# Third weight difference of each Strassen set moved from the Vector engine to GpSimd, with its own semaphore and a later second difference

A Trainium2 kernel in raw Bass, reviewed for correctness before it was run.

## The reference

~~~python
import math
import jax, jax.numpy as jnp
from jax import lax
import numpy as np
D_MODEL = 4096
BATCH = 1
SEQ = 256
DEPTH = 1
MIX_WIDTH = D_MODEL
BRANCH_WIDTH = MIX_WIDTH // 4
HEAD_DIM = 128
N_FOX_HEADS = BRANCH_WIDTH // HEAD_DIM
N_SB_HEADS = BRANCH_WIDTH // HEAD_DIM
SSM_GROUP = 16
N_SSM_GROUPS = BRANCH_WIDTH // SSM_GROUP
SSM_STATE = 64
LRU_BLOCKS = 16
LRU_BLOCK = BRANCH_WIDTH // LRU_BLOCKS
CONV_WIDTH = 4
LRU_C = 8.0
Q_BLOCK = 128
RMS_EPS = 1e-6
N_IN = 12 * BRANCH_WIDTH + N_FOX_HEADS
kernel_name = "hybrid_fox_sb_s5_rglru_parallel"
def rmsnorm(x, g):
    xf = x.astype(jnp.float32)
    y = xf * lax.rsqrt(jnp.mean(xf * xf, axis=-1, keepdims=True) + RMS_EPS)
    return (y * g.astype(jnp.float32)).astype(x.dtype)
def _split_heads(t, n_heads):
    b, l, _ = t.shape
    return t.reshape(b, l, n_heads, HEAD_DIM).transpose(0, 2, 1, 3)
def _merge_heads(t):
    b, h, l, d = t.shape
    return t.transpose(0, 2, 1, 3).reshape(b, l, h * d)
def _to_blocks(t):
    b, h, l = t.shape[:3]
    t = t.reshape((b, h, l // Q_BLOCK, Q_BLOCK) + t.shape[3:])
    return jnp.moveaxis(t, 2, 0)
def forgetting_attention(q, k, v, log_f):
    b, h, l, d = q.shape
    nb = l // Q_BLOCK
    cum_f = jnp.cumsum(log_f, axis=-1)
    k_pos = jnp.arange(l)
    scale = d ** -0.5
    def one_block(args):
        q_blk, f_blk, bi = args
        q_pos = bi * Q_BLOCK + jnp.arange(Q_BLOCK)
        s = jnp.einsum('bhqd,bhkd->bhqk', q_blk, k).astype(jnp.float32) * scale
        s = s + f_blk[..., :, None] - cum_f[..., None, :]
        mask = k_pos[None, :] <= q_pos[:, None]
        p = jax.nn.softmax(jnp.where(mask, s, -jnp.inf), axis=-1)
        return jnp.einsum('bhqk,bhkd->bhqd', p.astype(v.dtype), v)
    out = lax.map(one_block, (_to_blocks(q), _to_blocks(cum_f), jnp.arange(nb)))
    return jnp.moveaxis(out, 0, 2).reshape(b, h, l, d)
def stick_breaking_attention(q, k, v):
    b, h, l, d = q.shape
    nb = l // Q_BLOCK
    k_pos = jnp.arange(l)
    scale = d ** -0.5
    def one_block(args):
        q_blk, bi = args
        q_pos = bi * Q_BLOCK + jnp.arange(Q_BLOCK)
        z = jnp.einsum('bhqd,bhkd->bhqk', q_blk, k).astype(jnp.float32) * scale
        mask = k_pos[None, :] < q_pos[:, None]
        log_keep = jnp.where(mask, jax.nn.log_sigmoid(-z), 0.0)
        after = lax.cumsum(log_keep, axis=3, reverse=True) - log_keep
        w = jnp.where(mask, jnp.exp(jax.nn.log_sigmoid(z) + after), 0.0)
        return jnp.einsum('bhqk,bhkd->bhqd', w.astype(v.dtype), v)
    out = lax.map(one_block, (_to_blocks(q), jnp.arange(nb)))
    return jnp.moveaxis(out, 0, 2).reshape(b, h, l, d)
def _linear_scan(a, bx):
    def combine(left, right):
        a_l, b_l = left
        a_r, b_r = right
        return a_r * a_l, a_r * b_l + b_r
    _, hs = lax.associative_scan(combine, (a, bx), axis=1)
    return hs
def s5_mixer(u, a_re, a_im, log_dt, b_re, b_im, c_re, c_im, d_skip, w_glu, b_glu):
    bsz, l, w = u.shape
    uf = u.astype(jnp.float32).reshape(bsz, l, N_SSM_GROUPS, SSM_GROUP)
    dt = jnp.exp(log_dt.astype(jnp.float32))[:, None]
    lam = lax.complex(a_re.astype(jnp.float32), a_im.astype(jnp.float32))
    lam_bar = jnp.exp(lam * dt)
    b_c = lax.complex(b_re.astype(jnp.float32), b_im.astype(jnp.float32))
    b_bar = ((lam_bar - 1.0) / lam)[..., None] * b_c
    bu = jnp.einsum('gph,blgh->blgp', b_bar, uf.astype(jnp.complex64))
    states = _linear_scan(jnp.broadcast_to(lam_bar, bu.shape), bu)
    c_c = lax.complex(c_re.astype(jnp.float32), c_im.astype(jnp.float32))
    y = jnp.einsum('ghp,blgp->blgh', c_c, states).real
    y = y + d_skip.astype(jnp.float32).reshape(N_SSM_GROUPS, SSM_GROUP) * uf
    y = jax.nn.gelu(y.reshape(bsz, l, w))
    y = y * jax.nn.sigmoid(y @ w_glu.astype(jnp.float32) + b_glu.astype(jnp.float32))
    return y.astype(u.dtype)
def rglru_mixer(xb, conv_w, conv_b, w_r, b_r, w_i, b_i, lam):
    bsz, l, w = xb.shape
    xc = lax.conv_general_dilated(
        xb, conv_w[:, None, :], window_strides=(1,), padding=[(CONV_WIDTH - 1, 0)],
        dimension_numbers=('NWC', 'WIO', 'NWC'), feature_group_count=w) + conv_b
    xf = xc.astype(jnp.float32)
    xblk = xf.reshape(bsz, l, LRU_BLOCKS, LRU_BLOCK)
    r = jax.nn.sigmoid(jnp.einsum('blni,nio->blno', xblk, w_r.astype(jnp.float32)).reshape(bsz, l, w)
                       + b_r.astype(jnp.float32))
    i = jax.nn.sigmoid(jnp.einsum('blni,nio->blno', xblk, w_i.astype(jnp.float32)).reshape(bsz, l, w)
                       + b_i.astype(jnp.float32))
    log_a = LRU_C * r * jax.nn.log_sigmoid(lam.astype(jnp.float32))
    a = jnp.exp(log_a)
    bx = jnp.sqrt(-jnp.expm1(2.0 * log_a)) * (i * xf)
    return _linear_scan(a, bx).astype(xb.dtype)
def hybrid_layer(h, g_pre, w_in, b_forget, ssm_a_re, ssm_a_im, ssm_log_dt, ssm_b_re, ssm_b_im,
                 ssm_c_re, ssm_c_im, ssm_d, w_glu, b_glu, conv_w, conv_b, w_rgate, b_rgate,
                 w_igate, b_igate, lru_lambda, w_out, g_post):
    bw = BRANCH_WIDTH
    u = rmsnorm(h, g_pre)
    p = u @ w_in
    sizes = [bw] * 4 + [N_FOX_HEADS] + [bw] * 4 + [bw] * 2 + [bw] * 2
    (fq, fk, fv, fgate, f_logit, sq, sk, sv, sgate,
     su, ssm_gate, lx, lru_gate) = jnp.split(p, np.cumsum(sizes)[:-1].tolist(), axis=-1)
    log_f = jax.nn.log_sigmoid(f_logit.astype(jnp.float32) + b_forget.astype(jnp.float32))
    o_fox = forgetting_attention(_split_heads(fq, N_FOX_HEADS), _split_heads(fk, N_FOX_HEADS),
                                 _split_heads(fv, N_FOX_HEADS), log_f.transpose(0, 2, 1))
    o_fox = _merge_heads(o_fox) * jax.nn.silu(fgate)
    o_sb = stick_breaking_attention(_split_heads(sq, N_SB_HEADS), _split_heads(sk, N_SB_HEADS),
                                    _split_heads(sv, N_SB_HEADS))
    o_sb = _merge_heads(o_sb) * jax.nn.silu(sgate)
    o_ssm = s5_mixer(su, ssm_a_re, ssm_a_im, ssm_log_dt, ssm_b_re, ssm_b_im, ssm_c_re, ssm_c_im,
                     ssm_d, w_glu, b_glu) * jax.nn.silu(ssm_gate)
    o_lru = rglru_mixer(lx, conv_w, conv_b, w_rgate, b_rgate, w_igate, b_igate,
                        lru_lambda) * jax.nn.silu(lru_gate)
    mixed = jnp.concatenate([o_fox, o_sb, o_ssm, o_lru], axis=-1) @ w_out
    return h + rmsnorm(mixed, g_post)
def setup_inputs(seed: int = 0) -> dict:
    key = jax.random.key(seed)
    ks = jax.random.split(key, 24)
    f32 = jnp.float32
    bw, g, pst, hg = BRANCH_WIDTH, N_SSM_GROUPS, SSM_STATE, SSM_GROUP
    nrm = lambda k, shape, s: jax.random.normal(k, shape, f32) * s
    x = jax.random.normal(ks[0], (BATCH, SEQ, D_MODEL), f32)
    g_pre = 1.0 + nrm(ks[1], (DEPTH, D_MODEL), 0.02)
    w_in = nrm(ks[2], (DEPTH, D_MODEL, N_IN), D_MODEL ** -0.5)
    b_forget = jax.random.uniform(ks[3], (DEPTH, N_FOX_HEADS), f32, 1.0, 6.0)
    ssm_a_re = -0.5 + nrm(ks[4], (DEPTH, g, pst), 0.01)
    ssm_a_im = math.pi * jnp.arange(pst, dtype=f32) + nrm(ks[5], (DEPTH, g, pst), 0.01)
    ssm_log_dt = jax.random.uniform(ks[6], (DEPTH, g), f32, math.log(1e-3), math.log(1e-1))
    ssm_b_re = nrm(ks[7], (DEPTH, g, pst, hg), (2 * hg) ** -0.5)
    ssm_b_im = nrm(ks[8], (DEPTH, g, pst, hg), (2 * hg) ** -0.5)
    ssm_c_re = nrm(ks[9], (DEPTH, g, hg, pst), (2 * pst) ** -0.5)
    ssm_c_im = nrm(ks[10], (DEPTH, g, hg, pst), (2 * pst) ** -0.5)
    ssm_d = nrm(ks[11], (DEPTH, bw), 1.0)
    w_glu = nrm(ks[12], (DEPTH, bw, bw), bw ** -0.5)
    b_glu = nrm(ks[13], (DEPTH, bw), 0.02)
    conv_w = nrm(ks[14], (DEPTH, CONV_WIDTH, bw), CONV_WIDTH ** -0.5)
    conv_b = nrm(ks[15], (DEPTH, bw), 0.02)
    w_rgate = nrm(ks[16], (DEPTH, LRU_BLOCKS, LRU_BLOCK, LRU_BLOCK), LRU_BLOCK ** -0.5)
    b_rgate = nrm(ks[17], (DEPTH, bw), 0.1)
    w_igate = nrm(ks[18], (DEPTH, LRU_BLOCKS, LRU_BLOCK, LRU_BLOCK), LRU_BLOCK ** -0.5)
    b_igate = nrm(ks[19], (DEPTH, bw), 0.1)
    a_c = jax.random.uniform(ks[20], (DEPTH, bw), f32, 0.9, 0.999)
    s = a_c ** (1.0 / LRU_C)
    lru_lambda = jnp.log(s) - jnp.log1p(-s)
    w_out = nrm(ks[21], (DEPTH, MIX_WIDTH, D_MODEL), MIX_WIDTH ** -0.5)
    g_post = 1.0 + nrm(ks[22], (DEPTH, D_MODEL), 0.02)
    return {"x": x, "g_pre": g_pre, "w_in": w_in, "b_forget": b_forget,
            "ssm_a_re": ssm_a_re, "ssm_a_im": ssm_a_im, "ssm_log_dt": ssm_log_dt,
            "ssm_b_re": ssm_b_re, "ssm_b_im": ssm_b_im, "ssm_c_re": ssm_c_re, "ssm_c_im": ssm_c_im,
            "ssm_d": ssm_d, "w_glu": w_glu, "b_glu": b_glu, "conv_w": conv_w, "conv_b": conv_b,
            "w_rgate": w_rgate, "b_rgate": b_rgate, "w_igate": w_igate, "b_igate": b_igate,
            "lru_lambda": lru_lambda, "w_out": w_out, "g_post": g_post}
def reference(x, g_pre, w_in, b_forget, ssm_a_re, ssm_a_im, ssm_log_dt, ssm_b_re, ssm_b_im,
              ssm_c_re, ssm_c_im, ssm_d, w_glu, b_glu, conv_w, conv_b, w_rgate, b_rgate,
              w_igate, b_igate, lru_lambda, w_out, g_post):
    h = x
    for layer in range(DEPTH):
        h = hybrid_layer(h, g_pre[layer], w_in[layer], b_forget[layer], ssm_a_re[layer],
                         ssm_a_im[layer], ssm_log_dt[layer], ssm_b_re[layer], ssm_b_im[layer],
                         ssm_c_re[layer], ssm_c_im[layer], ssm_d[layer], w_glu[layer], b_glu[layer],
                         conv_w[layer], conv_b[layer], w_rgate[layer], b_rgate[layer],
                         w_igate[layer], b_igate[layer], lru_lambda[layer], w_out[layer],
                         g_post[layer])
    return h
_drawn_inputs = setup_inputs
def setup_inputs(seed=0):
    import zlib
    import numpy as np
    out = dict(_drawn_inputs(seed))
    spreads = {}
    factors = {'ssm_a_re': 64.0,
     'ssm_a_im': 31.504,
     'ssm_log_dt': 32.024,
     'ssm_b_re': 44.536,
     'ssm_b_im': 44.48,
     'ssm_c_re': 44.76,
     'ssm_c_im': 45.24,
     'b_glu': 8.0,
     'b_rgate': 6.531,
     'b_igate': 3.875,
     'g_post': 11.743}
    for name, (base, spread) in spreads.items():
        noise = np.random.default_rng([zlib.crc32(name.encode()), seed]).standard_normal(out[name].shape)
        drawn = base * np.exp(spread * noise) if base else spread * noise
        out[name] = __import__('jax').numpy.asarray(drawn.astype(out[name].dtype))
    for name, factor in factors.items():
        out[name] = (out[name] * factor).astype(out[name].dtype)
    return out
~~~

## The kernel before

This version passed the check below.

Parts that the change does not touch are left out, as marked.

~~~python
import math
from contextlib import ExitStack
import concourse.bass as bass
from concourse import mybir
F32 = mybir.dt.float32
F32R = mybir.dt.float32r
BF16 = mybir.dt.bfloat16
ACT = mybir.ActivationFunctionType
ALU = mybir.AluOpType
AX = mybir.AxisListType
P = 128
D = 4096
T = 256
TT = T // P
NK = D // P
BW = D // 4
FT = BW // P
BLK = 512
JB = BLK // P
KC = 2
CH = NK // KC
CW = KC * BLK
RING = 4
LEAD = RING - 1
STATE, HG = 64, 16
SJ = 4
N_IN_BLOCKS = 24
N_OUT_BLOCKS = D // BLK
N_BLOCKS = N_IN_BLOCKS + N_OUT_BLOCKS
B_SRC, B_QK, B_V, B_G1, B_G2, B_OUT = 0, 4, 12, 16, 20, 24
GLU_B = B_V + 1
GLU_CH = FT
EPS = 1e-6
QK_SCALE = float(P) ** -0.25
LRU_C = 8.0
ROUND = 1.5 * 2.0 ** 23
TWO_PI = 6.283185
# ... lines 38 to 40 left out
NEG = -1.0e30
SSM0, LRU0, FOX0, SB0, KEY0 = 0, FT, 2 * FT, 3 * FT, 4 * FT
PC = {}
# ... lines 44 to 48 left out
NPAR = _at
TAP0, CONV_B, B_R, B_I, LOG_A, B_GLU = 0, 4, 5, 6, 7, 8
N_PAIRS = 3
SETS = NK // (2 * KC)
S_SETS = (0, 2, 4, 6)
COMB_SETS = (0, 2, 4, 6)
PAIR_RING = RING + 1
S_OPS, N_OPS = 7, 4
B11, B22, T1, B21, T3, T2, T4 = range(S_OPS)
SET0 = [sum(S_OPS if n in S_SETS else N_OPS for n in range(t)) for t in range(SETS + 1)]
PAIR_OPS = SET0[SETS]
N_PAIR_OPS = N_PAIRS * PAIR_OPS
OPS0 = B_OUT * CH + GLU_CH + CH
RAW0 = (B_OUT * CH + GLU_CH + CH) // RING
OUT_LAST = N_OUT_BLOCKS - 1
# ... lines 64 to 71 left out
def hybrid_trunk(nc, x, par, bt, ct, wfg, wglu, wri, gpost, wall, out):
    ctx = ExitStack()
    with ctx:
        def sb(name, shape, dt=F32):
            return ctx.enter_context(nc.sbuf_tensor(name, shape, dt))
        def sem(name):
            return ctx.enter_context(nc.semaphore(name))
# ... lines 79 to 82 left out
        with nc.sbuf_tensor("br_r", [P, 6 * FT, T], F32R) as br_r:
            pass
        br = sb("br", [P, 6 * FT, T])
        with nc.sbuf_tensor("y_vals", [P, TT, 2 * BW], F32R) as y_vals:
            pass
        vals = sb("vals", [P, TT, 2 * BW])
        with nc.sbuf_tensor("w_hi_last", [P, CW], F32R) as cross_r:
            pass
        cross = sb("cross", [P, JB, T])
        with nc.sbuf_tensor("scr_r", [P, D + CW], F32R) as scr_r:
# ... lines 93 to 99 left out
        neg_rows = nc.dram_tensor("neg_f_rows", (FT, T), F32, kind="Internal").ap()
# ... lines 101 to 104 left out
        main = ctx.enter_context(nc.psum_tensor("main", [P, 4, BLK], F32))
        side = ctx.enter_context(nc.psum_tensor("side", [P, 4, BLK], F32))
# ... lines 107 to 112 left out
        PE_COLS = len(pe_banks) * BLK
# ... lines 114 to 127 left out
        def out_slot(c):
            return ((N_PAIR_OPS + RING) % PAIR_RING + c) % RING
        def raw_at(t, j):
            return w_raw[:, j, :] if t % 2 == 0 else raw_two[j]
        def comb(t, j):
# ... lines 133 to 190 left out
        HW, QW = D // 2, D // 4
# ... lines 192 to 199 left out
        w_used = sem("w_used")
        tm_done = sem("tm_done")
        bank_free = sem("bank_free")
        t_done, t_free = sem("t_done"), sem("t_free")
        squared, rms_act, rms_dve = sem("squared"), sem("rms_act"), sem("rms_dve")
        xt_done, u_hi, u_lo = sem("xt_done"), sem("u_hi"), sem("u_lo")
        consts, const_steps = sem("consts"), sem("const_steps")
        pa, pd = sem("pa"), sem("pd")
        wf_zero, wf_ready, u_ready = sem("wf_zero"), sem("wf_ready"), sem("u_ready")
        fl_mm, fl_act, fl_dve = sem("fl_mm"), sem("fl_act"), sem("fl_dve")
        bt_in, ct_in, p5_ready, su_ready = sem("bt_in"), sem("ct_in"), sem("p5_ready"), sem("su_ready")
        s5_ang, s5_frac, s5_trig, s5_cosd = sem("s5_ang"), sem("s5_frac"), sem("s5_trig"), sem("s5_cosd")
        s5_cq, s5_cprime = sem("s5_cq"), sem("s5_cprime")
        s5_bmm, s5_cmm, s5_dve, s5_done, side_free = (sem(n) for n in
                                                      ("s5_bmm", "s5_cmm", "s5_dve", "s5_done", "side_free"))
        gelu_done, wr_in = sem("gelu_done"), sem("wr_in")
        y_hi, y_lo = sem("y_hi"), sem("y_lo")
        lru_v, lru_mm, lru_act, lru_done = sem("lru_v"), sem("lru_mm"), sem("lru_act"), sem("lru_done")
        glu_act, glu_free, glu_sig, glu_applied = (sem(n) for n in ("glu_act", "glu_free", "glu_sig", "glu_applied"))
        lf_ready, qs_ready, vs_ready = sem("lf_ready"), sem("qs_ready"), sem("vs_ready")
        dec_mm, neg_f_out, neg_f_in, bias_copy, bias_ready, at_biased = (sem(n) for n in (
            "dec_mm", "neg_f_out", "neg_f_in", "bias_copy", "bias_ready", "at_biased"))
        at_scores, at_max, at_exp, at_inv, at_norm = (sem(n) for n in
                                                      ("at_scores", "at_max", "at_exp", "at_inv", "at_norm"))
        at_tr, at_ptd, at_out, at_o = sem("at_tr"), sem("at_ptd"), sem("at_out"), sem("at_o")
        sb_act, sb_dve = sem("sb_act"), sem("sb_dve")
        mix_hi, mix_lo = sem("mix_hi"), sem("mix_lo")
        comb_sum, comb_hi, comb_lo = sem("comb_sum"), sem("comb_hi"), sem("comb_lo")
        weighed = sem("weighed")
        raw_x = [sem(f"raw_x{n}") for n in range(RING)]
        t_sum, p1_out, s_sum, c_sum = sem("t_sum"), sem("p1_out"), sem("s_sum"), sem("c_sum")
        g_in, xl_in = sem("g_in"), [sem("xl_in0"), sem("xl_in1")]
        o_sq, o_ss = sem("o_sq"), sem("o_ss")
        fin_act, fin_dve, fin_sum, stored = (sem(n) for n in ("fin_act", "fin_dve", "fin_sum", "stored"))
        fin_base, fin_diag, fin_pe, fin_row = (sem(n) for n in ("fin_base", "fin_diag", "fin_pe", "fin_row"))
        N_CONST = 8
        T_AT, S5_T_AT = 1, 4
        LAST = RING + 1
        FOX_AT, SB_AT = (T_AT, 6, 11), (T_AT, 7, 13)
        LRU_AT = (1, 8)
        MIX_AT, MIX_LATE = (4, 5, 6, 7, 10, 11, 12, 13, 15), 3
        PAR_BLOCK = 2
        COMB_AT, COMB_LATE = {4: 0, 7: 1, 10: 2}, SET0[3]
        FL_AT, FL_BLOCK = (2, 3, 4, 5, 6, 8, 10, 11), 2
        SPLIT = [2, 3, 4, 5] + [c + LEAD for c in range(4, CH + 1)]
        Y_AT = (9, 11, 13)
        TURN_AT, TRIG_AT = (CH - 2, 0, 3, 6), (0, 1, 4, 7)
        V_READ = B_G1 * TT
        IN_FREE = N_IN_BLOCKS * TT
        T_GATE = B_V
        block = ctx.enter_context(nc.Block())
        @block.sync
        def _(sp):
            def load_x(n):
                for a in range(TT):
                    sp.dma_start(x_rows[:, a, n * BLK:(n + 1) * BLK],
                                 x[a * P:(a + 1) * P, n * BLK:(n + 1) * BLK]).then_inc(x_in[n], 16)
            def load(b, c):
                sp.dma_start(w_raw[:, c % RING, :],
                             wall[bass.ds(b, 1), :, c * CW:(c + 1) * CW].rearrange("b p n -> (b p) n")
                             ).then_inc(raw_in[c % RING], 16)
            load_x(0)
            sp.dma_start(w_raw[:, 0, 0:BLK], wall[0, :, 0:BLK]).then_inc(raw_half, 16)
            sp.dma_start(w_raw[:, 0, BLK:CW], wall[0, :, BLK:CW]).then_inc(raw_in[0], 16)
            load(0, 1)
            load_x(1)
# ... lines 266 to 269 left out
            for c in range(CH):
                sp.wait_ge(lo_ready, c + 1)
                load((c + RING) // CH, (c + RING) % CH)
                if 4 <= c + 3 < D // BLK:
                    load_x(c + 3)
            def load_glu(f):
                sp.dma_start(w_raw[:, f % RING, :], wglu[f:f + 1, :, :].rearrange("f p n -> (f p) n")
                             ).then_inc(raw_in[f % RING], 16)
            with sp.Fori(1, GLU_B - 1) as b:
                for c in range(CH):
                    sp.wait_ge(lo_ready, b * CH + c + 1)
                    load(b + (c + RING) // CH, (c + RING) % CH)
            for c in range(CH + GLU_CH):
                sp.wait_ge(lo_ready, (GLU_B - 1) * CH + c + 1)
                n = c + RING
                if n < CH:
# ... lines 286 to 290 left out
            with sp.Fori(GLU_B, B_OUT) as b:
                for c in range(CH):
                    sp.wait_ge(lo_ready, b * CH + (GLU_CH + c + 1))
                    load(b + (c + RING) // CH, (c + RING) % CH)
            for c in range(CH - RING):
                sp.wait_ge(lo_ready, B_OUT * CH + (GLU_CH + c + 1))
                load(B_OUT, c + RING)
            def load_set(p, t):
                for j in (0, 1, 2, 3) if p == 0 and t == 0 else (2, 3, 0, 1) if t == SETS - 1 else (0, 2, 3, 1):
                    if t >= 2:
                        sp.wait_ge(lo_ready, OPS0 + p * PAIR_OPS + raw_last_op(t - 2, j) + 1)
                    elif p > 0:
                        sp.wait_ge(lo_ready, OPS0 + (p - 1) * PAIR_OPS + raw_last_op(t + SETS - 2, j) + 1)
                    elif t == 0:
                        sp.wait_ge(lo_ready, OPS0 - RING + j + 1)
                    else:
                        sp.wait_ge(at_o, 2 * FT)
                        sp.wait_ge(t_free, T_GATE + B_OUT - B_G1)
                        sp.wait_ge(comb_lo, 4 * len(COMB_AT))
                    b, c = B_OUT + 1 + 2 * p + j // KC, 2 * t + j % 2
                    sp.dma_start(raw_at(t, j), wall[b, :, c * CW:(c + 1) * CW]
                                 ).then_inc(raw_in[j] if t % 2 == 0 else raw_x[j], 16)
            for p in range(N_PAIRS):
                for t in range(SETS):
                    load_set(p, t)
            for c in range(CH):
                if c < RING:
                    sp.wait_ge(lo_ready, OPS0 + (N_PAIRS - 1) * PAIR_OPS + raw_last_op(SETS - 2, c) + 1)
                else:
                    sp.wait_ge(lo_ready, OPS0 + N_PAIR_OPS + c - RING + 1)
                load(N_BLOCKS - 1, c)
            for n, (a, lo, hi) in enumerate(pieces):
                sp.wait_ge(fin_sum, n + 1)
                sp.dma_start(out[a * P:(a + 1) * P, lo:hi], mixed[:, a, lo:hi]).then_inc(stored, 16)
            sp.wait_ge(stored, 16 * (len(pieces) + len(pe_banks)))
        @block.tensor
        def _(pe):
            def chunk_tm(b, c, bank0, free, mixed_parts=False, past=0, slot0=0):
                pe.wait_ge(lo_ready, b * CH + (past + c + 1))
                if mixed_parts:
                    pe.wait_ge(mix_lo, KC * (c + 1))
# ... lines 332 to 345 left out
            def first_chunk():
                for k in range(KC):
# ... lines 348 to 350 left out
                    else:
                        pe.wait_ge(lo_ready, 1)
                    wh, wl = w_hi[:, 0, k * BLK:(k + 1) * BLK], w_lo[:, 0, k * BLK:(k + 1) * BLK]
                    for a in range(TT):
# ... lines 355 to 486 left out
            def glu_chunk(f):
                pe.wait_ge(lo_ready, GLU_B * CH + f + 1)
                if f >= 2:
                    pe.wait_ge(glu_free, f - 1)
# ... lines 491 to 498 left out
            pe.wait_ge(t_free, T_GATE)
            pe.wait_ge(y_lo, len(y_groups))
            for f in range(GLU_CH):
                glu_chunk(f)
# ... lines 503 to 566 left out
            def pair_product(m, parts, bank, first, last):
                pe.wait_ge(lo_ready, OPS0 + m + 1)
                hi, lo = split_slot(m)
                for kk in range(KC):
# ... lines 571 to 581 left out
            def strassen_set(p, t):
                m, k0 = p * PAIR_OPS + SET0[t], 2 * KC * t
                first, last = t == S_SETS[0], t == S_SETS[-1]
                if first:
                    if p > 0:
                        pe.wait_ge(p1_out, p)
                pair_product(m + B11, mixed_parts(k0, 0), P1_BANK, first, last).then_inc(w_used, 1)
                if p == 0:
                    pe.wait_ge(comb_lo, 4 * COMB_SETS.index(t) + 4)
                if first and p > 0:
                    pe.wait_ge(c_sum, 4 * p - 3)
                pair_product(m + B22, comb_parts(t, 3), P3_BANK, first, False).then_inc(w_used, 1)
                if first:
                    if p == 0:
                        pe.wait_ge(at_o, 2 * FT)
                    else:
                        pe.wait_ge(s_sum, 4 * p)
                pair_product(m + T1, comb_parts(t, 0), P5_BANK, first, last).then_inc(w_used, 1)
                if first:
                    if p == 0:
                        pe.wait_ge(bank_free, IN_FREE + TT)
                    else:
                        pe.wait_ge(c_sum, 4 * p - 1)
                pair_product(m + B21, mixed_parts(k0 + KC, 0), P2_BANK, first, False).then_inc(w_used, 1)
                pair_product(m + T3, comb_parts(t, 2), P7_BANK, first, last).then_inc(w_used, 1)
                pair_product(m + T2, comb_parts(t, 1), P6_BANK, first, last).then_inc(w_used, 1)
                if first and p > 0:
                    pe.wait_ge(c_sum, 4 * p)
                pair_product(m + T4, mixed_parts(k0 + KC, 1), P4_BANK, first, False).then_inc(w_used, 1)
            def plain_set(p, t):
                m, k0 = p * PAIR_OPS + SET0[t], 2 * KC * t
                last = t == SETS - 1
                for i in range(RING):
# ... lines 615 to 618 left out
                    pair_product(m + i, mixed_parts(k, 0), top, False, done)
                    pair_product(m + i, mixed_parts(k, 1), low, t == 1 and j == 2, done).then_inc(w_used, 1)
            def last_block(n, u):
                def freed(a):
                    if a == 0:
                        pe.wait_ge(p1_out, N_PAIRS)
                    else:
                        pe.wait_ge(c_sum, 4 * N_PAIRS - 3)
                for c in range(CH - LAST):
                    chunk_tm(0, c, 2 * u, freed, past=OPS0 + N_PAIR_OPS, slot0=out_slot(0))
                for a in range(TT):
                    for c in range(CH - LAST, CH):
                        pe.wait_ge(lo_ready, OPS0 + N_PAIR_OPS + c + 1)
                        for kk in range(KC):
                            k, s = KC * c + kk, out_slot(c)
# ... lines 634 to 641 left out
            def last_rows():
                cols = lambda ap, n: ap[:, n * BLK:(n + 1) * BLK]
                pe.wait_ge(xl_in[1], 16 * FT)
                pe.wait_ge(s_sum, 4 * N_PAIRS)
                pe.wait_ge(c_sum, 4 * N_PAIRS)
                for n, bank in enumerate(pe_banks):
                    pe.matmul(bank, ident[:, :], cols(x_late[1], n), start=True, stop=False)
                pe.wait_ge(fin_diag, 1)
                for n, bank in enumerate(pe_banks):
                    pe.matmul(bank, diag, cols(mixed[:, 1, :], n), start=False, stop=True).then_inc(fin_pe, 1)
            first_out_block()
            pe.wait_ge(t_free, T_GATE + B_OUT - B_G1)
            for p in range(N_PAIRS):
                for t in range(SETS):
                    if t in S_SETS:
                        strassen_set(p, t)
                    else:
                        plain_set(p, t)
            last_block(N_OUT_BLOCKS - 1, 1)
            last_rows()
        @block.scalar
        def _(act):
            def high(b, c):
                act.wait_ge(raw_in[c % RING], b * (16 * CH // RING) + 16 * (c // RING + 1))
                if not (isinstance(b, int) and b * CH + c < RING):
                    act.wait_ge(w_used, b * CH + (c - RING + 1))
                act.activation(w_hi[:, c % RING, :], w_raw[:, c % RING, :], ACT.Copy).then_inc(hi_ready, 1)
            def high_pair(m):
                p, t, i = op_place(m)
                j = {B11: 0, B22: 3, T1: 0, B21: 1, T3: 2, T2: 3, T4: 1}[i] if t in S_SETS else plain_slot(t, i)
                if m == 0:
                    act.wait_ge(at_o, 2 * FT)
                if t in S_SETS and i in (T1, T2, T3, T4):
                    sums = 4 * (p * len(S_SETS) + S_SETS.index(t))
                    act.wait_ge(t_sum, sums + {T1: 1, T3: 2, T2: 3, T4: 4}[i])
                elif t % 2 == 0:
                    act.wait_ge(raw_in[j], 16 * (RAW0 + p * SETS // 2 + t // 2 + 1))
                else:
                    act.wait_ge(raw_x[j], 16 * (p * SETS // 2 + t // 2 + 1))
                act.wait_ge(w_used, OPS0 + m - PAIR_RING + 1)
                act.activation(split_slot(m)[0], raw_at(t, j), ACT.Copy).then_inc(hi_ready, 1)
            def high_out(c):
                act.wait_ge(raw_in[c % RING], 16 * (RAW0 + N_PAIRS * SETS // 2 + c // RING + 1))
                if c < CH - 1:
                    act.wait_ge(w_used, OPS0 + N_PAIR_OPS + c - (PAIR_RING if c < RING - 1 else RING) + 1)
                    act.activation(w_hi[:, out_slot(c), :], w_raw[:, c % RING, :],
                                   ACT.Copy).then_inc(hi_ready, 1)
                else:
                    act.activation(w_hi_last, w_raw[:, c % RING, :], ACT.Copy).then_inc(hi_ready, 1)
            def take_rows(b, place, func, scale, past=0):
                for a in range(TT):
                    if a < TT - 1:
                        act.wait_ge(tm_done, b * (TT - 1) + a + 1)
                    else:
                        act.wait_ge(w_used, b * CH + (past + CH))
                    act.activation(place(a), main[:, a, :], func, scale=scale[:, a:a + 1]).then_inc(bank_free, 1)
            def take_turned(n):
                act.wait_ge(t_done, n + 1)
                act.activation(br[:, bass.ds(n * JB, JB), :], turned, ACT.Copy).then_inc(t_free, 1)
            in_rows = lambda a: rows[:, a, :]
            act.dma_start(pars[:, :], par).then_inc(par_in, 16)
            act.wait_ge(consts, 2)
            act.activation(small[:, 145:146], small[:, 144:145], ACT.Copy)
            def square_half(a, h):
                for n in range(h * JB, (h + 1) * JB):
# ... lines 707 to 717 left out
            for k in range(4):
                take_high(k)
                if k == 1:
                    act.wait_ge(raw_half, 16)
                    act.activation(w_hi[:, 0, 0:BLK], w_raw[:, 0, 0:BLK], ACT.Copy).then_inc(hi_half, 1)
                    act.wait_ge(raw_in[0], 16)
                    act.activation(w_hi[:, 0, BLK:CW], w_raw[:, 0, BLK:CW], ACT.Copy).then_inc(hi_ready, 1)
                if k == 3:
# ... lines 726 to 1033 left out
        def _(dve):
# ... lines 1035 to 1235 left out
            def s5_block(i):
                for c in range(CH):
# ... lines 1238 to 1240 left out
                    if c // 3 < SJ:
# ... lines 1242 to 1263 left out
                        if part == 2:
                            dve.wait_ge(s5_dve, done + 5)
                            dve.tensor_tensor(wide(s5_m1), wide(s5_g), both(cos), ALU.mult).then_inc(s5_dve, 1)
                            dve.tensor_tensor(wide(s5_m2), wide(s5_g)[:, ::-1, :], wide(sin),
                                              ALU.mult).then_inc(s5_dve, 1)
                            dve.wait_ge(s5_dve, done + 7)
                            dve.tensor_tensor(hs, s5_m1, s5_m2, ALU.subtract).then_inc(s5_done, 1)
                    if c == 3 * SJ - 1 and not (isinstance(i, int) and i > 0):
                        dve.wait_ge(s5_cprime, i + 1)
# ... lines 1273 to 1280 left out
            def v_block(i):
                past = 0 if isinstance(i, int) and i == 0 else GLU_CH
                for c in range(CH):
# ... lines 1284 to 1286 left out
                    if c in Y_AT and isinstance(i, int) and i == 0:
# ... lines 1288 to 1290 left out
                        dve.tensor_tensor(group[:, :, T:2 * T], br[:, SSM0 + k:SSM0 + k + group.shape[1], :],
                                          group[:, :, 0:T].bitcast(F32), ALU.subtract).then_inc(y_lo, 1)
                    if c == 0 and isinstance(i, int) and i == 1:
                        add_glu(FT - 1)
# ... lines 1295 to 1298 left out
                    for a, at in enumerate(LRU_AT):
                        f, done = i * 2 + a, i * 18 + 9 * a
                        now = lambda n: lru_now[:, n:n + 1]
                        if c == at:
                            dve.wait_ge(lo_ready, (i + B_V) * CH + (past + at + LEAD + 1))
                            dve.tensor_scalar(lru_now, lru_par[:, f, :], 1.0, None, ALU.mult).then_inc(lru_v, 1)
                            dve.tensor_scalar(lru_x, br[:, LRU0 + f, :], 1.0, None, ALU.mult).then_inc(lru_v, 1)
                            dve.wait_ge(lru_v, done + 2)
                            dve.tensor_scalar(lru_xc, lru_x, now(TAP0 + 3), now(CONV_B), ALU.mult,
                                              ALU.add).then_inc(lru_v, 1)
                            for s in range(1, 4):
                                dve.wait_ge(lru_v, done + 2 + s)
                                dve.scalar_tensor_tensor(lru_xc[:, s:T], lru_x[:, 0:T - s], now(TAP0 + 3 - s),
                                                         lru_xc[:, s:T], ALU.mult, ALU.add).then_inc(lru_v, 1)
# ... lines 1313 to 1316 left out
                        if c == at + 6:
                            dve.wait_ge(lru_act, i * 12 + 6 * a + 6)
                            dve.tensor_tensor(lru_x, lru_ri[:, T:2 * T], lru_xc, ALU.mult).then_inc(lru_v, 1)
                            dve.wait_ge(lru_v, done + 8)
                            dve.tensor_tensor(lru_x, lru_x, lru_s, ALU.mult).then_inc(lru_v, 1)
                            dve.wait_ge(lru_v, done + 9)
                            dve.tensor_tensor_scan(br[:, LRU0 + f, :], lru_a, lru_x, 0.0, ALU.mult,
                                                   ALU.add).then_inc(lru_done, 1)
# ... lines 1325 to 1376 left out
            def mix_low(c):
                for k in range(KC * c, KC * (c + 1)):
                    dve.wait_ge(mix_hi, k + 1)
                    dve.tensor_tensor(acts[:, k, T:2 * T], br[:, k, :], acts[:, k, 0:T].bitcast(F32),
                                      ALU.subtract).then_inc(mix_lo, 1)
            def make_combs(n):
                t = COMB_SETS[n]
# ... lines 1384 to 1389 left out
                if n:
                    dve.wait_ge(comb_lo, done)
                dve.tensor_tensor(into(0), part(k1, 1), part(k2, 1), ALU.add).then_inc(comb_sum, 1)
                dve.tensor_tensor(into(2), part(k1, 0), part(k1, 1), ALU.subtract).then_inc(comb_sum, 1)
                dve.wait_ge(comb_sum, done + 1)
                dve.tensor_tensor(into(1), into(0), part(k1, 0), ALU.subtract).then_inc(comb_sum, 1)
                dve.wait_ge(comb_sum, done + 3)
                dve.tensor_tensor(into(3), part(k2, 0), into(1), ALU.subtract).then_inc(comb_sum, 1)
            def comb_low(n):
                t = COMB_SETS[n]
                dve.wait_ge(comb_sum, 4 * n + 4)
                for q, j in enumerate((0, 2, 1, 3)):
                    dve.wait_ge(comb_hi, 4 * n + q + 1)
                    dve.tensor_tensor(comb(t, j)[:, :, P:2 * P], comb_sums[n // 3][:, j, :, :],
                                      comb(t, j)[:, :, 0:P].bitcast(F32), ALU.subtract).then_inc(comb_lo, 1)
            def sb_block(i):
                for c in range(CH):
# ... lines 1407 to 1411 left out
                    for a in range(2):
# ... lines 1413 to 1417 left out
                        if c == SB_AT[a] + 2:
                            dve.wait_ge(sb_act, i * 6 + 3 * a + 3)
                            dve.scalar_tensor_tensor(at_sp, side[:, 0, 0:3 * P], 0.0, at_e, ALU.max,
                                                     ALU.add).then_inc(sb_dve, 1)
                            dve.wait_ge(sb_dve, done + 1)
                            dve.tensor_tensor_scan(at_r[:, 0:P][:, ::-1], ones[:, 0:P],
                                                   at_sp[:, 0:P][:, ::-1], 0.0, ALU.mult,
                                                   ALU.add).then_inc(sb_dve, 1)
                            dve.tensor_tensor_scan(at_r[:, P:3 * P][:, ::-1], ones,
                                                   at_sp[:, P:3 * P][:, ::-1], 0.0, ALU.mult,
                                                   ALU.add).then_inc(sb_dve, 1)
                            dve.wait_ge(sb_dve, done + 3)
                            dve.tensor_tensor(at_e, side[:, 0, 0:3 * P], at_r, ALU.subtract).then_inc(sb_dve, 1)
                    if c == T_AT + 3:
                        head_out(i * 2 + (FT - 1))
                    if c == SB_AT[2] + 1:
                        head_out(i * 2 + FT)
            with dve.Fori(0, B_OUT - B_G2 - 1) as i:
                sb_block(i)
            sb_block(B_OUT - B_G2 - 1)
            def first_rows():
                for a in range(TT):
                    dve.wait_ge(o_sq, a + 1)
                    dve.tensor_scalar(mixed[:, a, 0:BLK], main[:, a, :], 1.0, None, ALU.mult).then_inc(bank_free, 1)
                dve.tensor_copy(ss_all, ss_new).then_inc(o_ss, 1)
            def low_pair(m):
                p, t, i = op_place(m)
                j = {B11: 0, B22: 3, T1: 0, B21: 1, T3: 2, T2: 3, T4: 1}[i] if t in S_SETS else plain_slot(t, i)
                hi, lo = split_slot(m)
                dve.wait_ge(hi_ready, OPS0 + m + 1)
                dve.wait_ge(w_used, OPS0 + m - PAIR_RING + 1)
                dve.tensor_tensor(lo, raw_at(t, j), hi.bitcast(F32), ALU.subtract).then_inc(lo_ready, 1)
                if t not in S_SETS:
                    return
                b11, b21, b12, b22 = (raw_at(t, n) for n in range(RING))
                sums = 4 * (p * len(S_SETS) + S_SETS.index(t))
                if i == B11:
                    dve.wait_ge(raw_in[2], 16 * (RAW0 + p * SETS // 2 + t // 2 + 1))
                    dve.wait_ge(lo_ready, OPS0 + m + 1)
                    dve.tensor_tensor(b11, b12, b11, ALU.subtract).then_inc(t_sum, 1)
                if i == B22:
                    dve.wait_ge(t_sum, sums + 1)
                    dve.tensor_tensor(b12, b22, b12, ALU.subtract).then_inc(t_sum, 1)
                    dve.wait_ge(t_sum, sums + 2)
                    dve.wait_ge(lo_ready, OPS0 + m + 1)
                    dve.tensor_tensor(b22, b22, b11, ALU.subtract).then_inc(t_sum, 1)
                if i == B21:
                    dve.wait_ge(t_sum, sums + 3)
                    dve.wait_ge(lo_ready, OPS0 + m + 1)
                    dve.tensor_tensor(b21, b21, b22, ALU.subtract).then_inc(t_sum, 1)
            def low_out(c):
                dve.wait_ge(hi_ready, OPS0 + N_PAIR_OPS + c + 1)
                if c < CH - 1:
                    dve.wait_ge(w_used, OPS0 + N_PAIR_OPS + c - (PAIR_RING if c < RING - 1 else RING) + 1)
                    s = out_slot(c)
                    dve.tensor_tensor(w_lo[:, s, :], w_raw[:, c % RING, :], w_hi[:, s, :].bitcast(F32),
                                      ALU.subtract).then_inc(lo_ready, 1)
                else:
                    dve.tensor_tensor(w_lo_last, w_raw[:, c % RING, :], w_hi_last.bitcast(F32),
                                      ALU.subtract).then_inc(lo_ready, 1)
            def first_out_block():
                for c in range(CH):
                    if c + LEAD < CH:
                        low(B_OUT, GLU_CH + c + LEAD)
                    else:
                        low_pair(c + LEAD - CH)
                    if c == T_AT + 1:
                        head_out(2 * FT - 1)
                        dve.wait_ge(at_o, 2 * FT)
                        apply_gate(B_OUT - B_G1 - 1)
                    if MIX_LATE <= c < MIX_LATE + CH - len(MIX_AT):
                        mix_low(c - MIX_LATE + len(MIX_AT))
                    if c in COMB_AT:
                        make_combs(COMB_AT[c])
                    if c - 2 in COMB_AT:
                        comb_low(COMB_AT[c - 2])
                first_rows()
            def pair_cols(p, n):
                return slice((2 * p + 1 + n) * BLK, (2 * p + 2 + n) * BLK)
            def shared_sums(p):
                c11, c12, c21, c22 = (mixed[:, a, pair_cols(p, n)] for a in range(TT) for n in range(2))
                dve.wait_ge(w_used, OPS0 + p * PAIR_OPS + SET0[S_SETS[-1]] + S_OPS)
                dve.wait_ge(p1_out, p + 1)
                dve.tensor_tensor(c21, P6_BANK, c11, ALU.add).then_inc(s_sum, 1)
                dve.wait_ge(s_sum, 4 * p + 1)
                dve.tensor_tensor(c12, P5_BANK, c21, ALU.add).then_inc(s_sum, 1)
                dve.wait_ge(s_sum, 4 * p + 2)
                dve.tensor_tensor(c21, P7_BANK, c21, ALU.add).then_inc(s_sum, 1)
                dve.wait_ge(s_sum, 4 * p + 3)
                dve.tensor_tensor(c22, P5_BANK, c21, ALU.add).then_inc(s_sum, 1)
            def own_sum(p, n, a):
                bank = ((P2_BANK, P4_BANK), (P3_BANK, X22_BANK))[n][a]
                dve.wait_ge(w_used, OPS0 + p * PAIR_OPS + SET0[SETS - 1] + 2 * (1 - n) + 2)
                dve.wait_ge(s_sum, 4 * p + 4)
                part = mixed[:, a, pair_cols(p, n)]
                dve.tensor_tensor(part, bank, part, ALU.add).then_inc(c_sum, 1)
            def add_squares(p):
                for q in range(2):
# ... lines 1516 to 1602 left out
        def _(pool):
# ... lines 1604 to 1628 left out
            with pool.Fori(0, B_V - B_QK) as i:
                def fraction(j):
                    g = i * SJ + j
                    pool.wait_ge(s5_ang, g * 3 + 3)
                    if j:
                        pool.wait_ge(s5_trig, g * 4)
                    pool.tensor_tensor(s5_f, s5_k, s5_a, ALU.subtract).then_inc(s5_frac, 1)
                def output_factors():
                    now = lambda n: s5_now[:, n * SJ:(n + 1) * SJ].unsqueeze(2).to_broadcast([P, SJ, 2 * HG])
# ... lines 1638 to 1656 left out
            def make_bias(h, a):
                bias = at_bias[a]
                neg = all_neg_f[:, h, :, :] if isinstance(h, int) else all_neg_f[:, bass.ds(h, 1), :, :].rearrange(
                    "p h s t -> p (h s) t")
                pool.wait_ge(neg_f_in, 16)
                pool.tensor_tensor(bias[:, ::2, :], neg, causal[:, :].unsqueeze(1).to_broadcast([P, 2, P]),
                                   ALU.add).then_inc(bias_copy, 1)
                pool.tensor_copy(bias[:, 1, :], neg[:, 0, :]).then_inc(bias_ready, 1)
            fetch_queries(0)
            make_bias(0, 0)
            fetch_values(0)
            pool.wait_ge(at_scores, 1)
            fetch_queries(1)
            make_bias(1, 1)
            pool.wait_ge(at_out, 1)
            fetch_values(1)
            with pool.Fori(1, FT // 2) as i:
                for a in range(2):
                    h = i * 2 + a
                    pool.wait_ge(at_scores, h)
                    fetch_queries(h)
                    pool.wait_ge(at_max, h - 1)
                    make_bias(h, a)
                    pool.wait_ge(at_out, h)
                    fetch_values(h)
            with pool.Fori(FT, 2 * FT) as h:
                pool.wait_ge(at_scores, h)
                fetch_queries(h)
                pool.wait_ge(at_out, h)
                fetch_values(h)
def _lay_out(v):
    import numpy as np
    f32 = np.float32
    sizes = [BW] * 4 + [FT] + [BW] * 8
    at = np.cumsum([0] + sizes)
    names = ["fq", "fk", "fv", "fg", "fl", "sq", "sk", "sv", "sg", "su", "ug", "lx", "lg"]
    where = {n: int(a) for n, a in zip(names, at)}
    w_in, w_out = v["w_in"][0], v["w_out"][0]
    wall = np.empty((N_BLOCKS, P, NK, BLK), f32)
    order = ["su", "lx", "fq", "sq", "fk", "sk", "fv", "sv", "ug", "lg", "fg", "sg"]
    for n, name in enumerate(order):
        for half in range(BW // BLK):
            a = where[name] + half * BLK
            wall[n * (BW // BLK) + half] = w_in[:, a:a + BLK].reshape(NK, P, BLK).transpose(1, 0, 2)
    rows = np.concatenate([w_out[2 * BW:4 * BW], w_out[0:2 * BW]], axis=0)
    for n in range(N_OUT_BLOCKS):
        wall[N_IN_BLOCKS + n] = rows[:, n * BLK:(n + 1) * BLK].reshape(NK, P, BLK).transpose(1, 0, 2)
    wfg = w_in[:, where["fl"]:where["fl"] + FT].reshape(NK, P, FT).transpose(1, 0, 2)
    by_state = lambda a: a.reshape(BW // HG // 2, 2, STATE).transpose(1, 2, 0).reshape(P, -1)
    by_feature = lambda a: a.reshape(-1, P).T
    par = np.zeros((P, NPAR), f32)
    def put(name, a):
        par[:, PC[name][0]:PC[name][1]] = a
    put("g_pre", by_feature(v["g_pre"][0]))
    put("a_re", by_state(v["ssm_a_re"][0]))
    put("a_im", by_state(v["ssm_a_im"][0]))
    put("log_dt", by_state(np.repeat(v["ssm_log_dt"][0][:, None], STATE, axis=1)))
    put("b_forget", np.broadcast_to(np.tile(v["b_forget"][0], TT), (P, TT * FT)))
    put("ssm_d", by_feature(v["ssm_d"][0]))
    put("lam", by_feature(v["lru_lambda"][0]))
    lru = np.zeros((P, FT, 9), f32)
# ... lines 1718 to 1743 left out
def kernel(**inputs):
# ... lines 1745 to 1749 left out
    args = [nc.dram_tensor(f"in_{n}", a.shape, mybir.dt.from_np(a.dtype), kind="ExternalInput").ap()
            for n, a in arrays.items()]
    out = nc.dram_tensor("out_0", (T, D), F32, kind="ExternalOutput").ap()
# ... lines 1753 to 1756 left out
~~~

## The change

In each Strassen set the Vector engine both forms the low parts of the weights and forms four in-place differences of the raw blocks. This version hands the difference `b22 - b12` to GpSimd, which does it in two column halves and counts them on the new `t3_sum`. The Vector engine then forms `b22 - b11` one operation later, at T1, so GpSimd has time to finish reading `b22`. `t_sum` now counts three steps per set, and the waits on it are renumbered.

~~~diff
--- before.py
+++ after.py
@@ -226,9 +226,9 @@
         mix_hi, mix_lo = sem("mix_hi"), sem("mix_lo")
         comb_sum, comb_hi, comb_lo = sem("comb_sum"), sem("comb_hi"), sem("comb_lo")
         weighed = sem("weighed")
         raw_x = [sem(f"raw_x{n}") for n in range(RING)]
-        t_sum, p1_out, s_sum, c_sum = sem("t_sum"), sem("p1_out"), sem("s_sum"), sem("c_sum")
+        t_sum, t3_sum, p1_out, s_sum, c_sum = (sem(n) for n in ("t_sum", "t3_sum", "p1_out", "s_sum", "c_sum"))
         g_in, xl_in = sem("g_in"), [sem("xl_in0"), sem("xl_in1")]
         o_sq, o_ss = sem("o_sq"), sem("o_ss")
         fin_act, fin_dve, fin_sum, stored = (sem(n) for n in ("fin_act", "fin_dve", "fin_sum", "stored"))
         fin_base, fin_diag, fin_pe, fin_row = (sem(n) for n in ("fin_base", "fin_diag", "fin_pe", "fin_row"))
@@ -671,10 +671,13 @@
                 j = {B11: 0, B22: 3, T1: 0, B21: 1, T3: 2, T2: 3, T4: 1}[i] if t in S_SETS else plain_slot(t, i)
                 if m == 0:
                     act.wait_ge(at_o, 2 * FT)
                 if t in S_SETS and i in (T1, T2, T3, T4):
-                    sums = 4 * (p * len(S_SETS) + S_SETS.index(t))
-                    act.wait_ge(t_sum, sums + {T1: 1, T3: 2, T2: 3, T4: 4}[i])
+                    done = p * len(S_SETS) + S_SETS.index(t)
+                    if i == T3:
+                        act.wait_ge(t3_sum, 2 * done + 2)
+                    else:
+                        act.wait_ge(t_sum, 3 * done + {T1: 1, T2: 2, T4: 3}[i])
                 elif t % 2 == 0:
                     act.wait_ge(raw_in[j], 16 * (RAW0 + p * SETS // 2 + t // 2 + 1))
                 else:
                     act.wait_ge(raw_x[j], 16 * (p * SETS // 2 + t // 2 + 1))
@@ -1449,21 +1452,19 @@
                 dve.tensor_tensor(lo, raw_at(t, j), hi.bitcast(F32), ALU.subtract).then_inc(lo_ready, 1)
                 if t not in S_SETS:
                     return
                 b11, b21, b12, b22 = (raw_at(t, n) for n in range(RING))
-                sums = 4 * (p * len(S_SETS) + S_SETS.index(t))
+                done = p * len(S_SETS) + S_SETS.index(t)
                 if i == B11:
                     dve.wait_ge(raw_in[2], 16 * (RAW0 + p * SETS // 2 + t // 2 + 1))
                     dve.wait_ge(lo_ready, OPS0 + m + 1)
                     dve.tensor_tensor(b11, b12, b11, ALU.subtract).then_inc(t_sum, 1)
-                if i == B22:
-                    dve.wait_ge(t_sum, sums + 1)
-                    dve.tensor_tensor(b12, b22, b12, ALU.subtract).then_inc(t_sum, 1)
-                    dve.wait_ge(t_sum, sums + 2)
-                    dve.wait_ge(lo_ready, OPS0 + m + 1)
+                if i == T1:
+                    dve.wait_ge(t3_sum, 2 * done + 2)
+                    dve.wait_ge(lo_ready, OPS0 + m)
                     dve.tensor_tensor(b22, b22, b11, ALU.subtract).then_inc(t_sum, 1)
                 if i == B21:
-                    dve.wait_ge(t_sum, sums + 3)
+                    dve.wait_ge(t_sum, 3 * done + 2)
                     dve.wait_ge(lo_ready, OPS0 + m + 1)
                     dve.tensor_tensor(b21, b21, b22, ALU.subtract).then_inc(t_sum, 1)
             def low_out(c):
                 dve.wait_ge(hi_ready, OPS0 + N_PAIR_OPS + c + 1)
@@ -1683,8 +1684,19 @@
                 pool.wait_ge(at_scores, h)
                 fetch_queries(h)
                 pool.wait_ge(at_out, h)
                 fetch_values(h)
+            def third_difference(p, t):
+                done = p * len(S_SETS) + S_SETS.index(t)
+                b12, b22 = raw_at(t, 2), raw_at(t, 3)
+                pool.wait_ge(raw_in[3], 16 * (RAW0 + p * SETS // 2 + t // 2 + 1))
+                pool.wait_ge(t_sum, 3 * done + 1)
+                for n in range(KC):
+                    cols = slice(n * BLK, (n + 1) * BLK)
+                    pool.tensor_tensor(b12[:, cols], b22[:, cols], b12[:, cols], ALU.subtract).then_inc(t3_sum, 1)
+            for p in range(N_PAIRS):
+                for t in S_SETS:
+                    third_difference(p, t)
 def _lay_out(v):
     import numpy as np
     f32 = np.float32
     sizes = [BW] * 4 + [FT] + [BW] * 8
~~~

## The check

The check is the build for the chip, then a run in the instruction-level simulator with its race detector on. The run must end, and the outputs must be finite and agree with the reference within bounds. The ways it can end:

A. it passes
B. a data race: two accesses to the same memory (SBUF, PSUM or DRAM) that nothing orders, a PSUM bank conflict among them
C. a semaphore race: a wait that different increments can meet, or an increment or clear that is not ordered with a wait and can change what the wait sees
D. deadlock or hang: instructions wait on each other for ever, whether the build finds the cycle, the simulator stops, or the run times out
E. NaN or inf turns up in an output or on the way
F. wrong values: finite, but they differ from the reference by more than the check allows
G. a read of memory that was never written or still holds another tile's data, or an access out of bounds
H. the build refuses the kernel: no space, an operand or instruction that the hardware rules do not allow, or a check of the builder such as low-precision accumulation
I. the chip stops the program with an error

## The review, before the run

The in-place order per set is now as follows. DVE at B11 does b11 = b12 - b11, and GpSimd does b12 = b22 - b12. DVE at T1 does b22 = b22 - b11, and DVE at B21 does b21 = b21 - b22. The values equal the old ones, because b22 is still raw when GpSimd reads it and b11 is already the difference when b22 is updated.

**Counts.** There are 3 pairs x 4 sets, so `done` runs 0 to 11.
- `t_sum` gains 3 per set: B11, T1, B21. The map `{T1: 1, T2: 2, T4: 3}` matches, as does DVE's `3 * done + 2` at B21.
- `t3_sum` gains KC = 2 per set, and both readers wait for `2 * done + 2`.
- GpSimd's `raw_in[3]` target is the formula ACT uses for even sets. All of S_SETS is even, so `raw_at` is `w_raw`.

**b12.** GpSimd overwrites it after `t_sum` reaches `3 * done + 1`. That covers DVE's read at B11 and, through DVE's `raw_in[2]` wait, the load. ACT's T3 waits on `t3_sum`, and DVE's low part of T3 follows ACT through `hi_ready`. Safe.

**b22.** GpSimd waits on `raw_in[3]` before reading. DVE overwrites b22 after `t3_sum`, after B22's low part (`lo_ready, OPS0 + m`) and after ACT's read through `hi_ready`. Safe. The two column halves are disjoint.

**Deadlock.** GpSimd reaches `third_difference` after the last `fetch_values`. It then needs only DVE's B11 step and a load that already gates ACT's B22. In `first_out_block`, T1 of set 0 is `low_pair(2)` at c = 15, and B11 ran at c = 13. No cycle appears.

**Build and numerics.** fp32 SBUF subtract on GpSimd is allowed. It touches no PSUM, and only one semaphore is added.

**b11, the least trusted place.** The old `b22 - b11` ran in B22, before the low part of T1. DVE's last read of slot 0 was therefore the T1 split itself. Now `low_pair` at T1 first issues `dve.tensor_tensor(lo, raw_at(t, j), ...).then_inc(lo_ready, 1)`. Only then does it wait on `t3_sum` and read b11 in `dve.tensor_tensor(b22, b22, b11, ALU.subtract)`. The last reader of slot 0 now comes after the increment that announces T1.

The refill of slot 0 is in `load_set`: `sp.wait_ge(lo_ready, OPS0 + p * PAIR_OPS + raw_last_op(t - 2, j) + 1)`. `raw_last_op` is not shown and the change does not touch it. The load order `(0, 2, 3, 1)` fits last operations T1 = 2, T3 = 4, T2 = 5, T4 = 6 for those slots, so slot 0 most likely frees at T1.

With p = 0 and t = 2, SP waits for `lo_ready` at OPS0 + 3. The low part of T1 in set 0 (m = 2) gives exactly that count. SP may then start the DMA into `w_raw[:, 0, :]` while DVE is still held on `t3_sum` or is reading b11. DVE's wait on GpSimd widens that gap.

No earlier SP wait helps. The set 1 loads wait on `at_o`, `t_free` and `comb_lo`, none of which follows this subtraction. The same gap recurs at every Strassen set whose slot 0 is refilled, including across pairs and into the last block. The other slots stay covered: b22's later read is at B21 (3), before T2's low part (5), and b21's is before T4's.

It closes only if `raw_last_op` already gives B21 or later for slot 0, which the old code had no need for.

A 0.22, B 0.68, C 0.02, D 0.03, E 0.005, F 0.02, G 0.005, H 0.015, I 0.005

Forecast: B

## The result

The version failed with a data race.

~~~text
RaceCondition: Single-core race (core 0)
WRITE(w_raw) without proper synchronization with prior op READ(w_raw) which is DVE instruction #1061, but this WRITE is only synchronized with DVE instructions through #1060. The current op is SDMA packets on HWDGE queue of SP (qSPDynamicHW) engines 0,1,2,3,4,5,6,7,8,9,10,11,12,13,14,15 (#433 on engine 0).
Prior Instruction I-9770 : DVE TensorTensor wait:S[lo_ready]>=410 out=[dt.float32@w_raw_set+3072:[[4096, 128], [1, 1024]]] in=[dt.float32@w_raw_set+3072:[[4096, 128], [1, 1024]], dt.float32@w_raw_set:[[4096, 128], [1, 1024]]] op=AluOpType.subtract  update:S[t_sum]++1
Current Instruction I-484 :  SP DMACopy wait:S[lo_ready]>=411 out=[dt.float32@w_raw_set:[[4096, 128], [1, 1024]]] in=[dt.float32@in_wall_set+52432896:[[16384, 128], [1, 1024]]] queue=qSPDynamicHW mode=Copy oob_is_err=True cce_op=AluOpType.bypass single_packet=False ant_dge_precooked=True  update:S[raw_in0]+=16
~~~

## The repair

A later version passed the same check. Against the failing version:

~~~diff
--- before.py
+++ after.py
@@ -301,27 +301,33 @@
                         sp.wait_ge(lo_ready, OPS0 + p * PAIR_OPS + raw_last_op(t - 2, j) + 1)
                     elif p > 0:
                         sp.wait_ge(lo_ready, OPS0 + (p - 1) * PAIR_OPS + raw_last_op(t + SETS - 2, j) + 1)
                     elif t == 0:
                         sp.wait_ge(lo_ready, OPS0 - RING + j + 1)
                     else:
                         sp.wait_ge(at_o, 2 * FT)
                         sp.wait_ge(t_free, T_GATE + B_OUT - B_G1)
                         sp.wait_ge(comb_lo, 4 * len(COMB_AT))
+                    if j == 0 and (t - 2) in S_SETS:
+                        sp.wait_ge(t_sum, 3 * (p * len(S_SETS) + S_SETS.index(t - 2)) + 2)
+                    elif j == 0 and t == 0 and p > 0:
+                        sp.wait_ge(t_sum, 3 * p * len(S_SETS) - 1)
                     b, c = B_OUT + 1 + 2 * p + j // KC, 2 * t + j % 2
                     sp.dma_start(raw_at(t, j), wall[b, :, c * CW:(c + 1) * CW]
                                  ).then_inc(raw_in[j] if t % 2 == 0 else raw_x[j], 16)
             for p in range(N_PAIRS):
                 for t in range(SETS):
                     load_set(p, t)
             for c in range(CH):
                 if c < RING:
                     sp.wait_ge(lo_ready, OPS0 + (N_PAIRS - 1) * PAIR_OPS + raw_last_op(SETS - 2, c) + 1)
+                    if c == 0:
+                        sp.wait_ge(t_sum, 3 * N_PAIRS * len(S_SETS) - 1)
                 else:
                     sp.wait_ge(lo_ready, OPS0 + N_PAIR_OPS + c - RING + 1)
                 load(N_BLOCKS - 1, c)
             for n, (a, lo, hi) in enumerate(pieces):
                 sp.wait_ge(fin_sum, n + 1)
                 sp.dma_start(out[a * P:(a + 1) * P, lo:hi], mixed[:, a, lo:hi]).then_inc(stored, 16)
             sp.wait_ge(stored, 16 * (len(pieces) + len(pe_banks)))
         @block.tensor
         def _(pe):
~~~

## Which parts matter

Each of these was run through the same check:

- only the part of the repair at lines 310 to 310 (from `b, c = B_OUT + 1 + 2 * p + j // KC, 2 * t + j % 2`) of the failing version: failed with a data race, as before
- only the part of the repair at lines 319 to 319 (from `else:`) of the failing version: failed with a data race, as before

## Why

**The fault.** The change moved `b22 - b11` from the B22 call of `low_pair` to the T1 call. In both versions that call first issues the split, `dve.tensor_tensor(lo, raw_at(t, j), hi.bitcast(F32), ALU.subtract).then_inc(lo_ready, 1)`. The differences come after it. Before the change, b11 (slot 0 of `w_raw`) was last read on DVE by the T1 split. After it, the last reader is `dve.tensor_tensor(b22, b22, b11, ALU.subtract).then_inc(t_sum, 1)`, one instruction later. The refill of slot 0 still waited only on `lo_ready`.

**The numbers.** CH is 16 and GLU_CH is 8, so OPS0 = 24 * 16 + 8 + 16 = 408.
- The prior instruction waits for `S[lo_ready]>=410`. That is `lo_ready, OPS0 + m` with m = 2, which is T1 of pair 0, set 0. Its output is at offset 3072 (slot 3, b22), and its second input is at offset 0 (slot 0, b11).
- The T1 split is the 411th increment of `lo_ready`. The DMA waits for `S[lo_ready]>=411`, so `raw_last_op(0, 0)` is 2, the T1 operation.
- One block of `wall` holds 128 * 32 * 512 = 2097152 elements. The source offset 52432896 is 25 blocks plus 4096, so b = 25 and c = 4. In `load_set` that is p = 0, t = 2, j = 0.

The order is then: the T1 split raises `lo_ready` to 411, SP is released to write slot 0, and DVE still has to wait on `t3_sum` and read b11. The message says this: the write is ordered after DVE instruction #1060 and not after #1061.

**The repair.** `t_sum` rises three times per set, and its second rise is attached to the subtraction that reads b11. A wait for `3 * done + 2` is therefore a wait for that read to finish.
- Inside `load_set`, the refill at t = 2, 4 or 6 waits for the second rise of set t - 2. For p = 0 and t = 2 the target is 2.
- At t = 0 of a later pair, the previous user is set 6 of the pair before. The target is 3 * (4(p - 1) + 3) + 2 = 12p - 1, which is `3 * p * len(S_SETS) - 1`.
- In the last block, slot 0 was last used by pair 2, set 6. The target is 3 * 11 + 2 = 35, which is `3 * N_PAIRS * len(S_SETS) - 1`.

This is a cure. The instruction that reads b11 makes the increment that the writer waits for, and the wait is added only before the loads that reuse slot 0 after a Strassen set; SP's later loads queue behind it. Slots 1, 2 and 3 needed nothing, since each is still read for the last time by a later split.

**What the part runs decide.** The wait inside `load_set` alone and the wait in the last block alone each failed with a data race. Both places are needed. By the code, the first alone leaves the load of the last block open, and the second alone leaves the reported one. The messages of those runs are not shown. The two branches inside `load_set` were not run apart from each other; the same arithmetic calls for both.

## On a chip

Harm is possible on a chip. The engines run in parallel and synchronize only through semaphores (Trainium skill, "Trainium Architecture — The Big Picture"), and no semaphore wait puts the refill that SP issues after DVE's read of b11. The refill could therefore overwrite b11 before or while DVE reads it and give finite but wrong weights. Whether the timing hits the window was not run.

## The review in hindsight

The review was right in letter and in place. The deciding step was to ask which instruction now reads slot 0 last, and to set that against the increment the refill waits for: "The last reader of slot 0 now comes after the increment that announces T1." It inferred T1 = 2 for the unseen `raw_last_op` from the load order `(0, 2, 3, 1)` and predicted a wait at OPS0 + 3. The message shows exactly that, 411.

It also named the other reuses of slot 0, "including across pairs and into the last block". The repair adds waits at those places, and the part runs show that the last block needs its own. Its findings that the GpSimd difference and the other slots were ordered fit the repair, which left those lines alone and passed. No real flaw stands out.

## What to carry to other kernels

When an instruction moves later in an engine's stream, list every buffer it reads and find the increment that lets each buffer be refilled. If the read now follows that increment, that wait no longer orders the refill after the read, even though the reading engine's own waits are all correct. Check that the refill's waits cover the last read on each engine that reads the buffer. Check it at every place that reuses the buffer, the wrap to the next outer trip and the epilogue included: here neither part of the repair was enough alone.
